# A change to a kernel

A Trainium2 kernel in raw Bass. Each change is traced through the code before it is run; then its result is given, and at the end why.

## The inputs

From the reference program:

~~~python
D_MODEL = 1024
BATCH = 1
SEQ = 2048
DEPTH = 1
DEC_BATCH = 8
DEC_SEQ = 4
PAST_LEN = 8192
PAGE_SIZE = 128
HEAD_DIM = 64
MIX_WIDTH = D_MODEL
ATTN_SCALE = HEAD_DIM ** -0.5
H_A = MIX_WIDTH // 4 // HEAD_DIM
HKV_A = H_A // 2
WIN_A = 128
H_C = MIX_WIDTH // 4 // HEAD_DIM
HKV_C = H_C
C_BRANCHES = ((128, 1), (512, 4), (2048, 16))
WIN_C_MAX = 2048
D_INNER_B = MIX_WIDTH // 2
SSM_HEAD_DIM = 64
H_B = D_INNER_B // SSM_HEAD_DIM
SSM_GROUPS = 2
D_STATE = 128
CONV_K = 4
CONV_DIM = D_INNER_B + 2 * SSM_GROUPS * D_STATE
SSD_CHUNK = 128
D_FF = 4 * D_MODEL
NUM_BUCKETS = 32
REL_MAX_DIST = 2048
BLOCK = 128
EPS = 1e-6
IN_SPLITS = (H_A * HEAD_DIM, HKV_A * HEAD_DIM, HKV_A * HEAD_DIM,
             H_C * HEAD_DIM, HKV_C * HEAD_DIM, HKV_C * HEAD_DIM,
             D_INNER_B, CONV_DIM, H_B)
IN_COLS = sum(IN_SPLITS)
kernel_name = "hymba_swa_ssd_dilated_decoder_step"
~~~

The reference program's inputs, by name, type and shape:

~~~text
x_prompt: float32 [1, 2048, 1024]
x_sample: float32 [8, 4, 1024]
cache_a_k: float32 [1, 8, 128, 2, 64]
cache_a_v: float32 [1, 8, 128, 2, 64]
cache_c_k: float32 [1, 8, 2048, 4, 64]
cache_c_v: float32 [1, 8, 2048, 4, 64]
state_ssm: float32 [1, 8, 8, 64, 128]
state_conv: float32 [1, 8, 3, 1024]
norm_mix_g: float32 [1, 1024]
w_in: float32 [1, 1024, 2824]
a_q_norm_g: float32 [1, 64]
a_k_norm_g: float32 [1, 64]
a_sinks: float32 [1, 4]
c_q_norm_g: float32 [1, 64]
c_k_norm_g: float32 [1, 64]
rel_bias: float32 [32, 8]
conv_w: float32 [1, 4, 1024]
conv_b: float32 [1, 1024]
dt_bias: float32 [1, 8]
a_log: float32 [1, 8]
d_skip: float32 [1, 8]
ssm_norm_g: float32 [1, 512]
w_out: float32 [1, 1024, 1024]
norm_mlp_g: float32 [1, 1024]
w_up: float32 [1, 1024, 4096]
w_down: float32 [1, 4096, 1024]
~~~

## The kernel

This version passes the check below. Parts that the changes do not touch are left out, as marked.

~~~python
from contextlib import ExitStack
import collections
import itertools
import math
import numpy as np
import concourse.bass as bass
from concourse import mybir
from concourse.alu_op_type import AluOpType as ALU
ACT = mybir.ActivationFunctionType
AX = mybir.AxisListType
F32 = mybir.dt.float32
F16 = mybir.dt.float16
BF16 = mybir.dt.bfloat16
P = 128
D = 1024
KT = D // P
SEQ, DEC_N, DEC_T = 2048, 8, 4
NS = DEC_N * DEC_T
TOK = SEQ + NS
NT = SEQ // P
HD = 64
# ... lines 22 to 28 left out
WS = 64.0
# ... lines 30 to 36 left out
class Alloc:
    def __init__(self, nc, ctx, stage, before=None):
        self.nc, self.ctx, self.stage, self.before = nc, ctx, stage, before
# ... lines 40 to 42 left out
    def sb(self, name, shape, dt=F32):
        return self.ctx.enter_context(self.nc.sbuf_tensor(f"{self.stage}_{name}", shape, dt))
    def ps(self, name, shape, dt=F32):
        return self.ctx.enter_context(self.nc.psum_tensor(f"{self.stage}_{name}", shape, dt))
    def sem(self, name):
        self.own.append(self.nc.alloc_semaphore(f"{self.stage}_{name}"))
        return self.own[-1]
    def sems(self, name, n):
        return [self.sem(f"{name}{i}") for i in range(n)]
# ... lines 52 to 64 left out
def spread(ap, shape):
    return ap.unsqueeze(len(ap.shape)).to_broadcast(shape)
def tokens(nc, io, before):
    with ExitStack() as ctx:
        a = Alloc(nc, ctx, "tok", before)
        BLOCKS = ((1024, 4, P), (SEQ, 1, NS), (1536, 4, P), (0, 4, P), (512, 4, P))
        NBK, SMP = len(BLOCKS), 1
        NTURN, NPROD, RW, RT = 2, 6, 4, 4
        u = a.sb("u", [P, 2, 2, KT, BW], F16)
        w_raw = a.sb("w_raw", [P, RW, TC])
        w_hi = a.sb("w_hi", [P, KT, TC], F16)
        w_lo = a.sb("w_lo", [P, KT, TC], F16)
        z_raw = a.sb("z_raw", [P, 2, 8, P])
# ... lines 78 to 83 stand in the diff
        ss = a.sb("ss", [P, 2, 4])
        rr = a.sb("rr", [P, 2, 4])
# ... lines 86 to 89 left out
        ident = a.sb("ident", [P, P])
        g_mix = a.sb("g_mix", [P, KT])
# ... lines 92 to 101 left out
        turned = [a.ps(f"turned{i}", [P, 512]) for i in range(NTURN)]
        prod = [a.ps(f"prod{i}", [P, 512]) for i in range(NPROD)]
        first_in, const_in, made, hot_in, lines_out, conv_in, conv_set, conv_kept, conv_out, g_ready = (
            a.sem(s) for s in ("first_in", "const_in", "made", "hot_in", "lines_out", "conv_in", "conv_set", "conv_kept", "conv_out", "g_ready"))
        w_in, x_in, z_in, z_out, u_out, tok_out = (
# ... lines 107 to 114 stand in the diff
            a.sem(s) for s in ("col_done", "col_taken", "tap", "conv_done", "silu_done", "col_out"))
        N_CONST = 6
        w_src = io["w_in"].rearrange("(k p) c -> p k c", p=P)
        def plan():
# ... lines 119 to 124 stand in the diff
                    yield "w", 0, k // 2, 0
# ... lines 126 to 142 stand in the diff
                        yield "prod", n, j, q
                        if todo and (j or q):
                            yield todo.pop(0)
                        if n == 2 and j < 3:
                            for i in range(8 + 3 * j + q, 9 + 3 * j + q):
                                if i < 16:
                                    yield "line", 0, i, 0
# ... lines 150 to 152 left out
        units = list(plan())
        tile_no, order, need, last_use = {}, {}, {}, {}
        counts = collections.Counter()
# ... lines 156 to 165 left out
        for kind, n, j, q in units:
# ... lines 167 to 173 left out
            elif kind == "prod":
                if q == 0:
                    tile_no[n, j] = len(tile_no)
                take_bank(("prod", n, j, q), taken)
            elif kind == "z":
                take_bank(("col", j), col_taken)
        def free(eng, *key):
# ... lines 181 to 188 stand in the diff
            return (512 * q, min(512, TC - 512 * q))
        with nc.Block() as block:
            @block.sync
            def _(sp):
                def load_x(n):
                    row, tiles, nt = BLOCKS[n]
# ... lines 195 to 200 stand in the diff
                        sp.wait_ge(wl_ready, k - RW + 1)
                    sp.dma_start(w_raw[:, k % RW, 0:QKV], w_src[:, k, 0:QKV]).then_inc(w_in[k % RW], 16)
                    sp.dma_start(w_raw[:, k % RW, QKV:TC], w_src[:, k, QKV + ZX:]).then_inc(w_in[k % RW], 16)
# ... lines 204 to 210 left out
                def store_u(n):
                    sp.wait_ge(ul_ready, turn_no[n, KT - 1] + 1)
# ... lines 213 to 218 stand in the diff
                    sp.wait_ge(tok_ready, t + 1)
                    sp.dma_start(io["tok"][row + j * P:row + j * P + nt, :], tok[0:nt, t % RT, :]).then_inc(tok_out[t % RT], 16)
# ... lines 221 to 225 left out
                sp.wait_ge(made, 1)
                sp.dma_start(table[0:32, :], io["rel_bias"]).then_inc(hot_in, 16)
                load_x(0)
# ... lines 229 to 234 stand in the diff
                for i, src in enumerate(("a_q_norm_g", "a_k_norm_g", "c_q_norm_g", "c_k_norm_g")):
# ... lines 236 to 242 left out
                store_line(0)
                store_line(1)
                last_tile = None
                for kind, n, j, q in units:
                    if kind == "prod" and q == 0:
                        if last_tile is None:
                            store_tok(0, 0)
                            store_tok(0, 1)
# ... lines 251 to 257 stand in the diff
                            store_u(n)
# ... lines 259 to 268 left out
                sp.dma_start(io["zs"].rearrange("(k p) t -> p k t", p=P)[:, :, SEQ:TOK], col_s[:, 0:4, :]).then_inc(col_out, 16)
                sp.dma_start(io["xc"].rearrange("(k p) t -> p k t", p=P)[:, :, SEQ:TOK], col_s[:, 4:12, :]).then_inc(col_out, 16)
                sp.wait_ge(conv_out, 16)
# ... lines 272 to 277 stand in the diff
                    sp.wait_ge(tok_out[i], 16 * len(range(i, 17, RT)))
            @block.gpsimd
            def _(pool):
                a.clear_last(pool)
                pool.memset(table[:, :], 1.0).then_inc(made, 1)
                pool.memset(eps[:, :], EPS).then_inc(made, 1)
# ... lines 284 to 289 left out
                for (n, j), t in tile_no.items():
                    nt = BLOCKS[n][2]
                    pool.wait_ge(head_scaled, t + 1)
                    pool.tensor_tensor(tok[0:nt, t % RT, 0:384], tok[0:nt, t % RT, 0:384], g_head[0:nt, 0:6, :].rearrange("p h d -> p (h d)"), ALU.mult)
                    pool.tensor_tensor(tok[0:nt, t % RT, 512:1024], tok[0:nt, t % RT, 512:1024],
                                       g_head[0:nt, 6:14, :].rearrange("p h d -> p (h d)"), ALU.mult).then_inc(tok_ready, 1)
# ... lines 296 to 298 left out
            def _(act):
                act.wait_ge(made, 2)
                act.preload_act_table_set("natural_log_exp_and_others")
                def rms(n):
# ... lines 303 to 309 stand in the diff
                    act.wait_ge(squared, tiles_before[n] + tiles)
                    act.activation(ss[0:nt, n % 2, 0:tiles], ss[0:nt, n % 2, 0:tiles], ACT.Ln, bias=eps[0:nt, :], scale=1.0 / D).then_inc(logged, 1)
                    act.wait_ge(logged, n + 1)
                    act.activation(rr[0:nt, n % 2, 0:tiles], ss[0:nt, n % 2, 0:tiles], ACT.Exp, scale=-0.5).then_inc(rms_ready, 1)
                def turn(n, k):
# ... lines 315 to 323 stand in the diff
                    bank, count = order["prod", n, j, q]
                    c0, w = cols(q)
# ... lines 326 to 328 left out
                    act.activation(tok[0:nt, t % RT, c0:c0 + w], bank[0:nt, 0:w], ACT.Copy, scale=1.0 / WS).then_inc(taken, 1)
                def heads(n, j):
                    t = tile_no[n, j]
                    nt = BLOCKS[n][2]
# ... lines 333 to 345 left out
                def col(c):
                    bank, _ = order["col", c]
# ... lines 348 to 350 left out
                    else:
                        act.activation(raw_s[:, c - 4, :, 3:7], bank[:, 0:NS].rearrange("p (n t) -> p n t", t=DEC_T), ACT.Copy,
                                       scale=1.0 / WS).then_inc(col_taken, 1)
                last_tile = last_z = None
                for kind, n, j, q in units:
                    if kind == "line" and j % 2:
                        act.wait_ge(line_done, j + 1)
                        if j >= 8:
# ... lines 359 to 367 stand in the diff
                        split_w(j)
# ... lines 369 to 385 left out
                    elif kind == "silu":
                        col(last_z)
                        heads(*last_tile)
                        act.wait_ge(conv_done, KT)
# ... lines 390 to 406 stand in the diff
                def head_sums(n, j):
                    t = tile_no[n, j]
                    nt = BLOCKS[n][2]
                    dve.wait_ge(taken, order["prod", n, j, 1][1])
                    if t:
                        dve.wait_ge(head_sum, t)
                    here = tok[0:nt, t % RT, :]
# ... lines 414 to 417 left out
                def head_scale(n, j):
                    t = tile_no[n, j]
                    nt = BLOCKS[n][2]
# ... lines 421 to 428 left out
                def conv(c):
# ... lines 430 to 435 left out
                    dst = col_s[:, c, :].rearrange("p (n t) -> p n t", t=DEC_T)
                    dve.tensor_scalar(dst, src[3], cw[:, k, 3:4], cb[:, k:k + 1], ALU.mult, ALU.add).then_inc(tap, 1)
                    for i in range(2):
                        dve.wait_ge(tap, 3 * k + i + 1)
                        dve.scalar_tensor_tensor(dst, src[i], cw[:, k, i:i + 1], dst, ALU.mult, ALU.add).then_inc(tap, 1)
                    dve.wait_ge(tap, 3 * k + 3)
                    dve.scalar_tensor_tensor(dst, src[2], cw[:, k, 2:3], dst, ALU.mult, ALU.add).then_inc(conv_done, 1)
                last_tile = last_z = None
                for kind, n, j, q in units:
                    if kind == "line" and j % 2 == 0:
                        dve.wait_ge(line_done, j + 1)
# ... lines 447 to 457 stand in the diff
                    elif kind == "pair":
# ... lines 459 to 462 left out
                    elif kind == "prod":
# ... lines 464 to 478 left out
            def _(pe):
# ... lines 480 to 492 stand in the diff
                    rows = slice(j * nt, (j + 1) * nt)
                    hi, lo = (u_of(n, part, k, BLOCKS[n][1] * nt)[:, rows] for part in range(2))
                    for i, (l, r) in enumerate(((hi, w_hi), (lo, w_hi), (hi, w_lo))):
                        last = pe.matmul(bank[0:nt, 0:w], l, r[:, k, c0:c0 + w], start=k == 0 and i == 0, stop=k == KT - 1 and i == 2, skip_group_check=True)
                    return last
                def pair():
                    for k in range(KT):
                        pe.wait_ge(ul_ready, turn_no[0, k] + 1)
# ... lines 501 to 524 left out
                for kind, n, j, q in units:
                    if kind == "line":
                        if j == 0:
                            pe.wait_ge(hot_in, 32)
                        free(pe, "line", j)
# ... lines 530 to 538 stand in the diff
                    elif kind == "prod":
                        one(n, j, q)
# ... lines 541 to 552 left out
def settle(nc, io, before):
    with ExitStack() as ctx:
        a = Alloc(nc, ctx, "settle", before)
        with nc.Block() as block:
            @block.gpsimd
            def _(pool):
# ... lines 559 to 561 left out
PIECES = (((0, 512),), ((512, 512),), ((1024, 512),), ((1536, 256), (1792, 288)))
NB = len(PIECES)
BW = 544
HF = 8
NDENSE, NSPARSE = 2, 6
def core(nc, io, before):
    with ExitStack() as ctx:
        a = Alloc(nc, ctx, "core", before)
        with ExitStack() as early:
            early.enter_context(nc.sbuf_tensor("core_pu", [P, 2, 2, KT, BW], F16))
            pu = before.left
            conv_raw = early.enter_context(nc.sbuf_tensor("core_conv_raw", [P, KT, 515], F32))
            col = early.enter_context(nc.sbuf_tensor("core_col", [P, 2, 4, 512], F32))
# ... lines 575 to 591 left out
        R, RW, AHEAD, XR = 5, 2, 2, 3
        ring = a.sb("ring", [P, R, 8, 2, P], F16)
        with ExitStack() as early:
            staged = early.enter_context(nc.sbuf_tensor("core_staged", [P, RW, 10 * P], F32))
        w_raw = [staged[:, i, 0:8 * P].rearrange("p (k c) -> p k c", c=P) for i in range(RW)]
        piece = a.sb("piece", [P, 10 * P])
# ... lines 598 to 606 stand in the diff
        sink = a.sb("sink", [P, 4])
        halo = a.sb("halo", [P, KT, 3])
        dense = [a.ps(f"dense{i}", [P, 512]) for i in range(NDENSE)]
        spare = [a.ps(f"spare{i}", [P, 512]) for i in range(NSPARSE)]
        kept_w = io["kept_w"]
# ... lines 612 to 619 stand in the diff
        y_done, y_act, y_dve, y_out, ys_out = a.sem("y_done"), a.sem("y_act"), a.sem("y_dve"), a.sems("y_out", 2), a.sem("ys_out")
        RQ, RK, RV, RO = 3, 3, 5, 4
# ... lines 622 to 632 left out
        turned, qk_hi, qk_ready, vh_ready, v_ready, s_done, top, maxed, neg_ready, p_ready, p_turned, hi_ready, lo_ready, o_done, o_ready = (
            a.sem(s) for s in ("turned", "qk_hi", "qk_ready", "vh_ready", "v_ready", "s_done", "top", "maxed", "neg_ready", "p_ready", "p_turned", "hi_ready",
                               "lo_ready", "o_done", "o_ready"))
# ... lines 636 to 657 left out
        rms = a.sb("rms", [P, 2, P])
# ... lines 659 to 667 left out
        yy_done, h_done, faded, state_ready, skipped, gated, sq_ready, g_done, g_log, rms_ready, m_ready, mh_ready, ml_ready = (
            a.sem(s) for s in ("yy_done", "h_done", "faded", "state_ready", "skipped", "gated", "sq_ready", "g_done", "g_log", "rms_ready", "m_ready",
                               "mh_ready", "ml_ready"))
# ... lines 671 to 720 left out
        pu_in, col_out = a.sems("pu_in", 2), a.sems("col_out", 2)
        col_done, col_taken, tap, conv_done, silu_done, conv_out, halo_set = (
            a.sem(s) for s in ("col_done", "col_taken", "tap", "conv_done", "silu_done", "conv_out", "halo_set"))
# ... lines 724 to 729 left out
        def width(b):
            return sum(w for _, w in PIECES[b])
        def pieces(b):
            return [(i, s - start(b), w) for i, (s, w) in enumerate(PIECES[b])]
# ... lines 734 to 839 left out
        units = list(plan())
        slot_of, slot_at, slot_free = {}, [], []
        order, bank_of, need, last_use = {}, {}, {}, {}
        counts = collections.Counter()
# ... lines 844 to 847 left out
        for kind, b, i, k in units:
# ... lines 849 to 857 left out
            if kind in ("out", "sum", "up", "down", "y", "tail"):
                for q, _, _ in pieces(b) if kind in ("out", "sum", "up", "down") else [(0, 0, 0)]:
                    order[kind, b, i, q] = counts[kind]
                    bank = counts["dense"] % NDENSE
                    bank_of[kind, b, i, q] = dense[bank]
                    counts[kind] += 1
                    counts["dense"] += 1
                    if kind in ("y", "tail"):
# ... lines 866 to 872 stand in the diff
            elif kind == "dt" and b:
# ... lines 874 to 931 left out
        y_no = {(kind, b, i): n + 1 for n, (kind, b, i) in enumerate((kind, b, i) for kind, b, i, _ in units if kind in ("y", "tail"))}
        y_count = {(b, i): n for n, (b, i) in enumerate((b, i) for kind, b, i, _ in units if kind == "y")}
        def free(eng, *key):
# ... lines 935 to 942 left out
        def raw_src(q):
# ... lines 944 to 946 left out
            if kind == "up":
# ... lines 948 to 950 left out
        def loads(q):
# ... lines 952 to 959 stand in the diff
                eng.wait_ge(y_out[y_count[b, i] % 2], 16 * (y_count[b, i] // 2))
            if kind == "tail" and i:
                eng.wait_ge(ys_out, 16)
# ... lines 963 to 968 left out
        with nc.Block() as block:
            @block.sync
            def _(sp):
# ... lines 972 to 994 left out
                def store_col(n, batch):
                    e = 3 * n + batch
                    sp.wait_ge(silu_done, e + 1)
                    dst = tiles_of[:, 4 * batch:4 * batch + 4, :] if batch < 2 else z_of
# ... lines 999 to 1022 left out
                        sp.dma_start(u[:, i, 2:6, 0:512], mix_of[i][:, 2:6, 0:512]).then_inc(mix_in, 16)
                def load_x(b, i):
# ... lines 1025 to 1036 stand in the diff
                    sp.dma_start(bias[:, BIAS_SLOT[kind], :, :], lines_at(io, kind, P - 1, [[LINE - 1, P], [P * LINE, 4], [1, 2 * P]])).then_inc(
                        bias_in[BIAS_SLOT[kind]], 16)
                def load_qkv(n):
                    kind, row, step, real, _ = att[n]
                    if n >= RQ:
                        sp.wait_ge(turned, n - RQ + 1)
# ... lines 1043 to 1046 left out
                def store_o(n):
                    kind, row, step, real, _ = att[n]
# ... lines 1049 to 1052 left out
                def load_chunk(c):
# ... lines 1054 to 1059 left out
                    cols = slice(c * P, (c + 1) * P)
# ... lines 1061 to 1274 left out
            def _(pool):
                a.clear_last(pool)
                pool.memset(dt_x[:, NT, :], 0.0).then_inc(ss_pool, 1)
                pool.memset(ones[:, :], 1.0).then_inc(made, 1)
                pool.memset(eps[:, :], EPS).then_inc(made, 1)
                pool.memset(v_hi[:, :, :, HD], 1.0).then_inc(made, 1)
                pool.memset(v_lo[:, :, :, HD], 0.0).then_inc(made, 1)
                pool.memset(state[:, 0, :], 0.0).then_inc(made, 1)
# ... lines 1283 to 1290 stand in the diff
                    pool.wait_ge(qkv_in[n % RQ], 16 * (n // RQ + 1))
# ... lines 1292 to 1342 left out
            def _(act):
# ... lines 1344 to 1350 left out
                def take_col(n, i):
                    bank = bank_of["col", n, i]
                    act.wait_ge(col_done, 12 * n + i + 1)
                    if i < KT:
# ... lines 1355 to 1362 left out
                        dst = conv_raw[:, i, 3:515]
                    else:
# ... lines 1365 to 1367 left out
                        dst = col[:, e % 2, i - KT, :]
                    act.activation(dst, bank[:, :], ACT.Copy, scale=1.0 / WS).then_inc(col_taken, 1)
                def silu(n, batch):
                    e = 3 * n + batch
                    if batch < 2:
                        act.wait_ge(conv_done, KT * n + 4 * batch + 4)
                    else:
                        act.wait_ge(col_taken, 12 * n + 12)
                    here = col[:, e % 2, :, :]
                    act.activation(here, here, ACT.Silu).then_inc(silu_done, 1)
                    act.preload_act_table_set("natural_log_exp_and_others")
# ... lines 1379 to 1393 stand in the diff
                                act.wait_ge(r2_ready, order["up", b - 1, 31, len(PIECES[b - 1]) - 1] + 1)
                            dst = ssum
                        else:
# ... lines 1397 to 1403 stand in the diff
                        act.wait_ge(total_done, n + 1)
                        act.activation(rs[:, off:off + w], bank_of["sum", b, 0, q][:, 0:w], ACT.Ln, bias=eps[:, :], scale=1.0 / D).then_inc(total_log, 1)
                    act.wait_ge(total_log, order["sum", b, 0, len(PIECES[b]) - 1] + 1)
                    w = width(b)
                    act.activation(rs[:, 0:w], rs[:, 0:w], ACT.Exp, scale=-0.5).then_inc(rs_ready, 1)
                    for i in range(KT):
                        act.wait_ge(un_ready, KT * b + i + 1)
                        act.activation(u[:, 0, i, 0:w], r2[:, i % 2, 0:w], ACT.Copy).then_inc(uh_ready, 1)
                def up(b, f):
# ... lines 1413 to 1575 left out
            def _(dve):
                def split(q):
                    if q < len(slot_at) and raw(q):
                        n = raw_no[q]
# ... lines 1580 to 1585 stand in the diff
                    def low(i):
                        dve.wait_ge(uh_ready, KT * b + i + 1)
                        dve.tensor_tensor(u[:, 1, i, 0:w], r2[:, i % 2, 0:w], u[:, 0, i, 0:w], ALU.subtract).then_inc(ul_ready, 1)
                    for i in range(KT):
                        if b or i >= 2:
                            dve.wait_ge(ul_ready, KT * b + i - 1)
                        dve.scalar_tensor_tensor(r2[:, i % 2, 0:w], h[:, i, 0:w], g[:, i:i + 1], rs[:, 0:w], ALU.mult, ALU.mult).then_inc(un_ready, 1)
                        if i:
                            low(i - 1)
                    low(KT - 1)
                def up(b, f):
# ... lines 1597 to 1605 left out
                def down(b, i):
                    for q, off, w in pieces(b):
# ... lines 1608 to 1611 left out
                        here = h[:, i % KT, off:off + w]
                        dve.scalar_tensor_tensor(here, bank_of["down", b, i, q][:, 0:w], HS * HS / WS, here, ALU.mult, ALU.add).then_inc(down_added, 1)
# ... lines 1614 to 1870 left out
                def sampled(kind, n, j):
# ... lines 1872 to 1913 left out
                    elif kind == "se":
# ... lines 1915 to 1924 left out
                        dve.tensor_tensor(so_lo[:, :, :], so[:, :, :], so_hi[:, :, :], ALU.subtract).then_inc(smp_step, 1)
                def turn(t):
                    dve.wait_ge(jh_ready, t + 1)
                    dve.tensor_tensor(j_lo[:, :, :], spare[2][:, :].rearrange("p (a c) -> p a c", c=P), j_hi[:, :, :], ALU.subtract).then_inc(jl_ready, 1)
                for kind, b, i, k in units:
# ... lines 1930 to 1936 stand in the diff
                    elif kind == "up":
                        up(b, i)
                    elif kind == "down":
                        down(b, i)
# ... lines 1941 to 1959 left out
            def _(pe):
# ... lines 1961 to 1970 left out
                def thrice(bank, w, k, hi, lo, first, last):
                    for j, (part, s) in enumerate(((0, hi), (0, lo), (1, hi))):
                        ins = pe.matmul(bank, w[:, k, part, :], s, start=first and j == 0, stop=last and j == 2, skip_group_check=True)
                    return ins
                def channels(n, i, half):
# ... lines 1976 to 1979 left out
                    w_s = weights("col", n, i)
                    for kk in range(4 * half, 4 * half + 4):
                        last = thrice(bank_of["col", n, i][:, :], w_s, kk, pu[:, n % 2, 0, kk, 0:512], pu[:, n % 2, 1, kk, 0:512], kk == 0, kk == KT - 1)
                    if half:
# ... lines 1984 to 2001 stand in the diff
                        bank = begin("sum", b, 0, q)
                        pe.wait_ge(summed, (KT - 1) * (b + 1))
                        pe.matmul(bank[:, 0:w], ones[:, 0:P], ssum[:, off:off + w], start=True, stop=True).then_inc(total_done, 1)
                def up(b, f):
                    if f == 0:
                        side = [(0, *piece) for piece in pieces(b)] if len(pieces(b)) == NDENSE else [(j, *pieces(b)[0]) for j in range(NDENSE)]
# ... lines 2008 to 2018 left out
                    w_s = weights("up", b, f)
# ... lines 2020 to 2024 left out
                def down(b, i):
                    w_s = weights("down", b, i)
# ... lines 2027 to 2286 left out
                for kind, b, i, k in units:
# ... lines 2288 to 2309 left out
                    elif kind == "turn":
                        turn(b)
                    elif kind in ("sq", "split", "sk", "sx", "sv", "se"):
                        sampled(kind, b, i)
    return a
# ... lines 2315 to 2320 stand in the diff
def bucket(d):
# ... lines 2322 to 2381 left out
    io = {k: nc.dram_tensor(f"in_{k}", v.shape, mybir.dt.from_np(v.dtype), kind="ExternalInput").ap() for k, v in arrays.items()}
    for k, shape in OUTS.items():
        io[k] = nc.dram_tensor(f"out_{k}", shape, F32, kind="ExternalOutput").ap()
    for k, (shape, dt) in SCRATCH.items():
        io[k] = nc.dram_tensor(f"scratch_{k}", shape, dt).ap()
# ... lines 2387 to 2393 left out
    last, prompt, sample = slice(SEQ - WIN, SEQ), slice(0, SEQ), slice(SEQ, TOK)
# ... lines 2395 to 2403 left out
~~~

## The check

Each version is built for the chip and then run in the instruction-level simulator with its race detector on. The run must end, and the outputs must be finite and agree with the reference within bounds. A version can fail by a data race, a semaphore race, a deadlock, NaN or inf, wrong values, a read of memory that it has not written, or a refusal by the build. The simulator fills memory that was never written with NaN and refuses most reads of bytes that still belong to an earlier tile. The race detector takes semaphore waits and drains, with what follows from them, as order. Queue order serves between TensorE's matmuls and transposes, except in the row-tile case below; on another engine it does not order a compute instruction's write after an earlier compute instruction's read, whatever the distance. It also counts as data races, when nothing orders them, two engines on one PSUM bank and 32-partition quadrant, reads included; two matmuls from different row tiles of one tiling mode into one bank and quadrant; and two Pool instructions in which different Q7 cores both read or both write the same 16 partitions, the cores being counted from each operand's start partition. A wait on an engine's compute instruction covers its earlier compute instructions. Most reads of SBUF or PSUM bytes last written under another tensor's name are refused, padding included.

## Change 1, to the kernel above

~~~diff
--- before.py
+++ after.py
@@ -78,6 +78,9 @@
         z_w = a.sb("z_w", [P, 2, 8, 2, P], F16)
         x = a.sb("x", [P, 2, 4, D])
         junk = a.sb("junk", [P, D], BF16)
+        xs = a.sb("xs", [P, 2, 512])
+        un = a.sb("un", [P, 2, 512])
+        rb = a.sb("rb", [P, 512])
         u_s = a.sb("u_s", [P, 2, KT, NS], F16)
         tok = a.sb("tok", [P, RT, TC])
         sq = a.sb("sq", [P, 14, HD])
@@ -107,8 +110,10 @@
             a.sems("w_in", RW), [a.sems(f"x_in{i}", 4) for i in range(2)], a.sems("z_in", 2), a.sems("z_out", 2), a.sems("u_out", 2), a.sems("tok_out", RT))
         wh_ready, wl_ready, zh_ready, zl_ready = (a.sem(s) for s in ("wh_ready", "wl_ready", "zh_ready", "zl_ready"))
         line_done, line_dve, line_act = a.sem("line_done"), a.sem("line_dve"), a.sem("line_act")
-        squared, logged, rms_ready, normed, turn_done, uh_ready, ul_ready, us_ready = (
-            a.sem(s) for s in ("squared", "logged", "rms_ready", "normed", "turn_done", "uh_ready", "ul_ready", "us_ready"))
+        squared, logged, rms_ready, turn_done, uh_ready, ul_ready, us_ready = (
+            a.sem(s) for s in ("squared", "logged", "rms_ready", "turn_done", "uh_ready", "ul_ready", "us_ready"))
+        spread_done, rb_ready, xs_ready, un_ready, xs_out = (
+            *(a.sem(s) for s in ("spread_done", "rb_ready", "xs_ready", "un_ready")), a.sems("xs_out", 2))
         prod_done, taken, head_sq, head_sum, head_log, head_rms, head_scaled, tok_ready = (
             a.sem(s) for s in ("prod_done", "taken", "head_sq", "head_sum", "head_log", "head_rms", "head_scaled", "tok_ready"))
         col_done, col_taken, tap, conv_done, silu_done, col_out = (
@@ -119,6 +124,7 @@
             for i in range(8):
                 yield "line", 0, i, 0
             yield "rms", 0, 0, 0
+            yield "spread", 0, 0, 0
             for k in range(KT):
                 yield "turn", 0, k, 0
                 if k % 2:
@@ -126,17 +132,20 @@
             for k in range(4, KT):
                 yield "w", 0, k, 0
             yield "pair", 0, 0, 0
-            todo = [("rms", 1, 0, 0)] + [("turn", 1, k, 0) for k in range(KT)] + [("rms", 2, 0, 0)] + [("turn", 2, k, 0) for k in range(KT)] + [("rms", 3, 0, 0)]
+            todo = [("rms", 1, 0, 0), ("rms", 2, 0, 0), None, ("spread", 1, 0, 0)] + [("turn", 1, k, 0) for k in range(KT)]
+            todo += [("spread", 2, 0, 0)] + [("turn", 2, k, 0) for k in range(KT)] + [("rms", 3, 0, 0)]
             for n, j in [(0, 2), (0, 3), (1, 0)]:
                 for q in range(3):
                     yield "prod", n, j, q
                     for _ in range(3 if n == 0 else 2):
                         if todo:
-                            yield todo.pop(0)
+                            unit = todo.pop(0)
+                            if unit:
+                                yield unit
             assert not todo
             c = 0
             for n in range(2, NBK):
-                todo = [("turn", n + 1, k, 0) for k in range(KT)] if n + 1 < NBK else []
+                todo = [("spread", n + 1, 0, 0)] + [("turn", n + 1, k, 0) for k in range(KT)] if n + 1 < NBK else []
                 todo += [("rms", n + 2, 0, 0)] if n + 2 < NBK else []
                 for j in range(4):
                     for q in range(3):
@@ -181,8 +190,21 @@
             if key in need:
                 eng.wait_ge(*need[key])
         turn_no = {(n, k): i for i, (n, k) in enumerate((n, k) for kind, n, k, _ in units if kind == "turn")}
+        turned_no = {(kind, n, k): i for i, (kind, n, k) in enumerate((kind, n, k) for kind, n, k, _ in units if kind in ("turn", "spread"))}
+        turned_as = list(turned_no)
         u_no = {n: i for i, n in enumerate(n for n in range(NBK) if n != SMP)}
         tiles_before = {n: sum(BLOCKS[i][1] for i in range(n)) for n in range(NBK)}
+        def turned_free(eng, kind, n, k):
+            i = turned_no[kind, n, k] - NTURN
+            if i >= 0:
+                was, m, j = turned_as[i]
+                if was == "spread":
+                    eng.wait_ge(rb_ready, m + 1)
+                else:
+                    eng.wait_ge(xs_ready, turn_no[m, j] + 1)
+                    eng.wait_ge(un_ready, turn_no[m, j] + 1)
+        def x_loads(n, j):
+            return 16 * sum(1 for i in range(n % 2, n + 1, 2) if BLOCKS[i][1] > j)
         def u_of(n, part, k, w):
             return u_s[:, part, k, 0:w] if n == SMP else u[:, u_no[n] % 2, part, k, 0:w]
         def cols(q):
@@ -195,6 +217,7 @@
                     for j in range(tiles):
                         if n >= 2:
                             sp.wait_ge(turn_done, turn_no[n - 2, KT - 1] + 1)
+                            sp.wait_ge(squared, tiles_before[n - 1])
                         sp.dma_start(x[0:nt, n % 2, j, :], io["x"][row + j * P:row + j * P + nt, :]).then_inc(x_in[n % 2][j], 16)
                 def load_w(k):
                     if k >= RW:
@@ -213,6 +236,11 @@
                     s = BLOCKS[n][0]
                     for part in range(2):
                         sp.dma_start(io["u"][part, :, :, s:s + 512], u[:, u_no[n] % 2, part, :, 0:512]).then_inc(u_out[u_no[n] % 2], 16)
+                def store_x(n, k):
+                    i = turn_no[n, k]
+                    s, w = BLOCKS[n][0], BLOCKS[n][1] * BLOCKS[n][2]
+                    sp.wait_ge(xs_ready, i + 1)
+                    sp.dma_start(io["xt"][:, k, s:s + w], xs[:, i % 2, 0:w]).then_inc(xs_out[i % 2], 16)
                 def store_tok(n, j):
                     t = tile_no[n, j]
                     row, _, nt = BLOCKS[n]
@@ -229,6 +257,9 @@
                 sp.dma_start(ident[:, :], io["ident"]).then_inc(first_in, 16)
                 sp.dma_start(g_mix[:, :], io["norm_mix_g"]).then_inc(first_in, 16)
                 for k in range(KT):
+                    if k >= RW:
+                        store_x(0, 2 * (k - RW))
+                        store_x(0, 2 * (k - RW) + 1)
                     load_w(k)
                 load_x(1)
                 load_x(2)
@@ -251,7 +282,10 @@
                         else:
                             store_tok(*last_tile)
                         last_tile = (n, j)
-                    elif kind == "turn" and n and j == KT - 1:
+                    elif kind == "turn" and n:
+                        store_x(n, j)
+                        if j < KT - 1:
+                            continue
                         if n + 2 < NBK:
                             load_x(n + 2)
                         if n != SMP and u_no[n] < 2:
@@ -272,6 +306,7 @@
                 sp.wait_ge(col_out, 32)
                 sp.wait_ge(lines_out, 64)
                 for i in range(2):
+                    sp.wait_ge(xs_out[i], 16 * len(turn_no) // 2)
                     sp.wait_ge(z_out[i], 16 * 6)
                     sp.wait_ge(u_out[i], 32)
                 for i in range(RT):
@@ -303,7 +338,7 @@
                     _, tiles, nt = BLOCKS[n]
                     for j in range(tiles):
                         t = tiles_before[n] + j
-                        act.wait_ge(x_in[n % 2][j], 16 * sum(1 for i in range(n % 2, n + 1, 2) if BLOCKS[i][1] > j))
+                        act.wait_ge(x_in[n % 2][j], x_loads(n, j))
                         if t:
                             act.wait_ge(squared, t)
                         act.activation(junk[0:nt, :], x[0:nt, n % 2, j, :], ACT.Square, accum_out=ss[0:nt, n % 2, j:j + 1]).then_inc(squared, 1)
@@ -315,9 +350,19 @@
                     i = turn_no[n, k]
                     w = BLOCKS[n][1] * BLOCKS[n][2]
                     act.wait_ge(turn_done, i + 1)
+                    if i >= 2:
+                        act.wait_ge(xs_out[i % 2], 16 * (i // 2))
+                    act.activation(xs[:, i % 2, 0:w], turned[turned_no["turn", n, k] % NTURN][:, 0:w], ACT.Copy).then_inc(xs_ready, 1)
                     if n != SMP and u_no[n] >= 2 and k == 0:
                         act.wait_ge(u_out[u_no[n] % 2], 32)
-                    act.activation(u_of(n, 0, k, w), turned[i % NTURN][:, 0:w], ACT.Copy, scale=g_mix[:, k:k + 1]).then_inc(uh_ready, 1)
+                    act.wait_ge(un_ready, i + 1)
+                    act.activation(u_of(n, 0, k, w), un[:, i % 2, 0:w], ACT.Copy).then_inc(uh_ready, 1)
+                def give_factors(n):
+                    w = BLOCKS[n][1] * BLOCKS[n][2]
+                    act.wait_ge(spread_done, n + 1)
+                    if n:
+                        act.wait_ge(un_ready, turn_no[n - 1, KT - 1] + 1)
+                    act.activation(rb[:, 0:w], turned[turned_no["spread", n, 0] % NTURN][:, 0:w], ACT.Copy).then_inc(rb_ready, 1)
                 def take(n, j, q):
                     t = tile_no[n, j]
                     nt = BLOCKS[n][2]
@@ -359,9 +404,9 @@
                             act.wait_ge(lines_out, 32)
                         act.activation(line[:, j // 4 % 2, j % 4, :], order["line", j][0][:, 0:LINE], ACT.Copy).then_inc(line_act, 1)
                     elif kind == "rms":
-                        if n == 0:
-                            act.wait_ge(first_in, 32)
                         rms(n)
+                    elif kind == "spread":
+                        give_factors(n)
                     elif kind == "turn":
                         turn(n, j)
                     elif kind == "w":
@@ -390,17 +435,24 @@
                         act.activation(col_s[:, :, :], col_s[:, :, :], ACT.Silu).then_inc(silu_done, 1)
             @block.vector
             def _(dve):
-                def norm(n):
-                    _, tiles, nt = BLOCKS[n]
-                    dve.wait_ge(rms_ready, n + 1)
-                    for j in range(tiles):
-                        dve.tensor_scalar(x[0:nt, n % 2, j, :], x[0:nt, n % 2, j, :], rr[0:nt, n % 2, j:j + 1], None, ALU.mult).then_inc(normed, 1)
+                def low(n, k):
+                    i = turn_no[n, k]
+                    w = BLOCKS[n][1] * BLOCKS[n][2]
+                    dve.wait_ge(uh_ready, i + 1)
+                    dve.tensor_tensor(u_of(n, 1, k, w), un[:, i % 2, 0:w], u_of(n, 0, k, w), ALU.subtract).then_inc(ul_ready, 1)
                 def turn(n, k):
                     i = turn_no[n, k]
                     w = BLOCKS[n][1] * BLOCKS[n][2]
-                    dve.wait_ge(uh_ready, i + 1)
-                    dve.scalar_tensor_tensor(u_of(n, 1, k, w), turned[i % NTURN][:, 0:w], g_mix[:, k:k + 1], u_of(n, 0, k, w),
-                                             ALU.mult, ALU.subtract).then_inc(ul_ready, 1)
+                    dve.wait_ge(turn_done, i + 1)
+                    dve.wait_ge(rb_ready, n + 1)
+                    if i >= 2:
+                        dve.wait_ge(ul_ready, i - 1)
+                    dve.scalar_tensor_tensor(un[:, i % 2, 0:w], turned[turned_no["turn", n, k] % NTURN][:, 0:w], g_mix[:, k:k + 1], rb[:, 0:w],
+                                             ALU.mult, ALU.mult).then_inc(un_ready, 1)
+                    if k:
+                        low(n, k - 1)
+                    if k == KT - 1:
+                        low(n, k)
                 def split_w(k):
                     dve.wait_ge(wh_ready, k + 1)
                     dve.scalar_tensor_tensor(w_lo[:, k, :], w_raw[:, k % RW, :], WS, w_hi[:, k, :], ALU.mult, ALU.subtract).then_inc(wl_ready, 1)
@@ -447,11 +499,9 @@
                         if j >= 8:
                             dve.wait_ge(lines_out, 32)
                         dve.tensor_copy(line[:, j // 4 % 2, j % 4, :], order["line", j][0][:, 0:LINE]).then_inc(line_dve, 1)
-                    elif kind == "rms":
-                        if n == 0:
+                    elif kind == "turn":
+                        if n == j == 0:
                             dve.wait_ge(first_in, 32)
-                        norm(n)
-                    elif kind == "turn":
                         turn(n, j)
                     elif kind == "w":
                         split_w(j)
@@ -480,13 +530,20 @@
                 def turn(n, k):
                     i = turn_no[n, k]
                     _, tiles, nt = BLOCKS[n]
-                    if i >= NTURN:
-                        pe.wait_ge(ul_ready, i - NTURN + 1)
+                    turned_free(pe, "turn", n, k)
                     for j in range(tiles):
                         if k == 0:
-                            pe.wait_ge(normed, tiles_before[n] + j + 1)
-                        last = pe.transpose(turned[i % NTURN][:, j * nt:(j + 1) * nt], x[0:nt, n % 2, j, k * P:(k + 1) * P], ident[0:nt, 0:nt])
+                            pe.wait_ge(x_in[n % 2][j], x_loads(n, j))
+                        last = pe.transpose(turned[turned_no["turn", n, k] % NTURN][:, j * nt:(j + 1) * nt], x[0:nt, n % 2, j, k * P:(k + 1) * P], ident[0:nt, 0:nt])
                     last.then_inc(turn_done, 1)
+                def spread_factors(n):
+                    _, tiles, nt = BLOCKS[n]
+                    turned_free(pe, "spread", n, 0)
+                    pe.wait_ge(rms_ready, n + 1)
+                    for j in range(tiles):
+                        last = pe.matmul(turned[turned_no["spread", n, 0] % NTURN][:, j * nt:(j + 1) * nt], rr[0:nt, n % 2, j:j + 1].to_broadcast([nt, P]),
+                                         ident[0:nt, 0:nt], start=True, stop=True)
+                    last.then_inc(spread_done, 1)
                 def thrice(bank, n, j, k, q):
                     nt = BLOCKS[n][2]
                     c0, w = cols(q)
@@ -530,9 +587,11 @@
                         head, i = j % 4 if j < 4 else 4 + j % 4, max(j // 4 - 1, 0)
                         pe.matmul(order["line", j][0][:, 0:LINE], table[:, head:head + 1].to_broadcast([33, P]), hot[:, i * LINE:(i + 1) * LINE],
                                   start=True, stop=True).then_inc(line_done, 1)
+                    elif kind == "spread":
+                        if n == 0:
+                            pe.wait_ge(first_in, 32)
+                        spread_factors(n)
                     elif kind == "turn":
-                        if n == j == 0:
-                            pe.wait_ge(first_in, 32)
                         turn(n, j)
                     elif kind == "pair":
                         pair()
@@ -598,9 +657,8 @@
         with ExitStack() as early:
             soft = early.enter_context(nc.sbuf_tensor("core_soft", [P, 10 * P], F32))
         halves = a.sb("halves", [P, 2, 10 * P], F16)
-        x = a.sb("x", [P, XR, 5, P])
+        x = a.sb("x", [P, XR, BW])
         ident = a.sb("ident", [P, P])
-        ident_w = a.sb("ident_w", [P, P])
         ones = a.sb("ones", [P, 256])
         g = a.sb("g", [P, KT])
         eps = a.sb("eps", [P, 1])
@@ -612,8 +670,8 @@
         const_in, ident_in, taps_in, made, mix_in = (a.sem(s) for s in ("const_in", "ident_in", "taps_in", "made", "mix_in"))
         raw_in, ring_in, kept, x_in = a.sems("raw_in", RW), a.sems("ring_in", R), a.sems("kept", R), a.sems("x_in", XR)
         hi_split, lo_split = a.sem("hi_split"), a.sem("lo_split")
-        out_done, out_sq, summed, total_done, total_log, rs_ready = (
-            a.sem(s) for s in ("out_done", "out_sq", "summed", "total_done", "total_log", "rs_ready"))
+        out_done, out_added, out_sq, summed, total_done, total_log, rs_ready = (
+            a.sem(s) for s in ("out_done", "out_added", "out_sq", "summed", "total_done", "total_log", "rs_ready"))
         un_ready, uh_ready, ul_ready = a.sem("un_ready"), a.sem("uh_ready"), a.sem("ul_ready")
         up_done, r_ready, r2_ready, rh_ready, rl_ready, down_done, down_added = (
             a.sem(s) for s in ("up_done", "r_ready", "r2_ready", "rh_ready", "rl_ready", "down_done", "down_added"))
@@ -866,7 +924,7 @@
                         counts["act" if i % 2 else "dve"] += 1
                         free = (y_act, counts["act"]) if i % 2 else (y_dve, counts["dve"])
                     else:
-                        free = ({"out": out_sq, "sum": total_log, "up": r_ready, "down": down_added}[kind], counts[kind])
+                        free = ({"out": out_added, "sum": total_log, "up": r_ready, "down": down_added}[kind], counts[kind])
                     claim((kind, b, i, q), f"dense{bank}", *free)
                 if kind in ("out", "up", "down"):
                     slot_free.append(({"out": out_done, "up": up_done, "down": down_done}[kind], counts[kind]))
@@ -952,8 +1010,6 @@
             return sum(1 for j in range(q % R, q + 1, R) if not raw(j))
         def stores(q):
             return sum(1 for j in range(q % R, q + 1, R) if raw(j))
-        def tiles(b, off, w):
-            return [(t, t * P - off, min(P, width(b) - t * P)) for t in range(off // P, -(-(off + w) // P))]
         def y_at(eng, kind, b, i):
             eng.wait_ge(y_done, y_no[kind, b, i])
             if kind == "y" and y_count[b, i] >= 2:
@@ -1025,12 +1081,9 @@
                     n = KT * b + i
                     if n >= XR:
                         bb, ii = (n - XR) // KT, (n - XR) % KT
-                        sp.wait_ge(out_done, order["out", bb, ii, len(PIECES[bb]) - 1] + 1)
+                        sp.wait_ge(out_added, order["out", bb, ii, len(PIECES[bb]) - 1] + 1)
                     s, w = start(b), width(b)
-                    cols = slice(i * P, (i + 1) * P)
-                    sp.dma_start(x[:, n % XR, 0:4, :], io["x"][s:s + 512, cols].rearrange("(t p) c -> p t c", p=P)).then_inc(x_in[n % XR], 16)
-                    if w > 512:
-                        sp.dma_start(x[0:w - 512, n % XR, 4, :], io["x"][s + 512:s + w, cols]).then_inc(x_in[n % XR], 16)
+                    sp.dma_start(x[:, n % XR, 0:w], io["xt"][:, i, s:s + w]).then_inc(x_in[n % XR], 16)
                 def load_bias(kind):
                     if kind == 0:
                         sp.wait_ge(top, 16)
@@ -1283,8 +1336,6 @@
                 pool.memset(conv_raw[:, :, 0:3], 0.0).then_inc(halo_set, 1)
                 pool.wait_ge(taps_in, 32)
                 pool.tensor_scalar(cw_last[:, :], cw[:, :, 3], 1.0 / WS, None, ALU.mult).then_inc(halo_set, 1)
-                pool.wait_ge(ident_in, 16)
-                pool.tensor_scalar(ident_w[:, :], ident[:, :], WS, None, ALU.mult).then_inc(made, 1)
                 pool.wait_ge(made, 1)
                 def split_v(n):
                     kind, _, _, real, _ = att[n]
@@ -1379,15 +1430,7 @@
                 def out(b, i):
                     for q, off, w in pieces(b):
                         n = order["out", b, i, q]
-                        bank = bank_of["out", b, i, q]
-                        act.wait_ge(out_done, n + 1)
-                        if b:
-                            act.wait_ge(y_done, y_no["y", b - 1, i])
-                        if b == i == 0:
-                            act.wait_ge(conv_done, KT * 4)
-                            for j in range(2):
-                                act.wait_ge(col_out[j], 16 * 6)
-                        act.activation(h[:, i, off:off + w], bank[:, 0:w], ACT.Copy, scale=1.0 / WS)
+                        act.wait_ge(out_added, n + 1)
                         if i == 0:
                             if b and q == 0:
                                 act.wait_ge(total_done, order["sum", b - 1, 0, len(PIECES[b - 1]) - 1] + 1)
@@ -1397,7 +1440,7 @@
                             if q == 0 and i >= 3:
                                 act.wait_ge(summed, (KT - 1) * b + i - 2)
                             dst = r[:, i % 2, :]
-                        act.activation(dst[:, off:off + w], bank[:, 0:w], ACT.Square, scale=1.0 / WS).then_inc(out_sq, 1)
+                        act.activation(dst[:, off:off + w], h[:, i, off:off + w], ACT.Square).then_inc(out_sq, 1)
                 def norm(b):
                     for q, off, w in pieces(b):
                         n = order["sum", b, 0, q]
@@ -1580,6 +1623,19 @@
                         dve.wait_ge(hi_split, n + 1)
                         dve.scalar_tensor_tensor(ring[:, q % R, :, 1, :], w_raw[n % RW], WS, ring[:, q % R, :, 0, :],
                                                  ALU.mult, ALU.subtract).then_inc(lo_split, 1)
+                def out(b, i):
+                    for q, off, w in pieces(b):
+                        n = order["out", b, i, q]
+                        if b:
+                            dve.wait_ge(y_done, y_no["y", b - 1, i])
+                        if b == i == 0:
+                            dve.wait_ge(conv_done, KT * 4)
+                            for j in range(2):
+                                dve.wait_ge(col_out[j], 16 * 6)
+                        dve.wait_ge(x_in[(KT * b + i) % XR], 16 * ((KT * b + i) // XR + 1))
+                        dve.wait_ge(out_done, n + 1)
+                        dve.scalar_tensor_tensor(h[:, i, off:off + w], bank_of["out", b, i, q][:, 0:w], 1.0 / WS, x[:, (KT * b + i) % XR, off:off + w],
+                                                 ALU.mult, ALU.add).then_inc(out_added, 1)
                 def norm(b):
                     w = width(b)
                     dve.wait_ge(rs_ready, b + 1)
@@ -1930,7 +1986,9 @@
                     if kind in ("out", "up", "down"):
                         for j in range(AHEAD + 1) if kind == "out" and b == i == 0 else (AHEAD,):
                             split(slot_of[kind, b, i] + j)
-                    if kind == "sum":
+                    if kind == "out":
+                        out(b, i)
+                    elif kind == "sum":
                         norm(b)
                     elif kind == "col" and k and i < KT:
                         conv(b, i)
@@ -1984,18 +2042,13 @@
                         last.then_inc(col_done, 1)
                 def out(b, i):
                     if i == 0:
-                        pe.wait_ge(made, 6)
+                        pe.wait_ge(made, 5)
                         pe.wait_ge(mix_in, 32 * (b + 3))
-                    n = KT * b + i
-                    here = [KT * bb + ii for bb in range(b + 1) for ii in range(KT) if KT * bb + ii <= n and (KT * bb + ii) % XR == n % XR]
-                    pe.wait_ge(x_in[n % XR], 16 * sum(2 if j // KT == NB - 1 else 1 for j in here))
                     w_s = weights("out", b, i)
                     for q, off, w in pieces(b):
                         bank = begin("out", b, i, q)
-                        for j, (t, at, rows) in enumerate(tiles(b, off, w)):
-                            pe.matmul(bank[:, at:at + rows], x[0:rows, n % XR, t, :], ident_w[0:rows, 0:rows], start=j == 0, stop=False, skip_group_check=True)
                         for kk in range(KT):
-                            last = thrice(bank[:, 0:w], w_s, kk, u[:, 0, kk, off:off + w], u[:, 1, kk, off:off + w], False, kk == KT - 1)
+                            last = thrice(bank[:, 0:w], w_s, kk, u[:, 0, kk, off:off + w], u[:, 1, kk, off:off + w], kk == 0, kk == KT - 1)
                         last.then_inc(out_done, 1)
                 def total(b):
                     for q, off, w in pieces(b):
@@ -2315,6 +2368,7 @@
 def build(nc, io):
     io["u"] = nc.dram_tensor("scratch_u", (2, P, KT, SEQ), F16).ap()
     io["kept_w"] = nc.dram_tensor("scratch_kept_w", (84, P, 8 * 2 * P), F16).ap()
+    io["xt"] = nc.dram_tensor("scratch_xt", (P, KT, TOK), F32).ap()
     last = None
     for stage in (tokens, settle, core):
         last = stage(nc, io, last)
~~~

### Trace

1. The hunks, in order.
- New SBUF in `tokens`: `xs [P,2,512]`, `un [P,2,512]`, `rb [P,512]`, all fp32.
- Semaphores: `normed` goes. `spread_done`, `rb_ready`, `xs_ready`, `un_ready`, `xs_out[2]` come.
- Plan: a `spread` unit before the turns of each block. `rms` 2 moves before `spread` 1.
- Helpers: `turned_no` numbers turns and spreads together over the two `turned` banks. `turned_free` and `x_loads` are new.
- SP: `load_x` also waits `squared`. `store_x` sends `xs` to `io["xt"]`. The final waits include `xs_out`.
- ACT: `turn` copies `turned` to `xs`, then `un` to the high half of `u`. `give_factors` fills `rb`.
- DVE: `norm` goes. `turn` makes `un` from `turned`, and `low` makes the low half.
- PE: `turn` transposes raw `x`. `spread_factors` multiplies a broadcast `rr` column by the identity.
- Core: `x` becomes `[P,XR,BW]`, `ident_w` goes, `out_added` comes, the residual add moves to DVE, ACT squares from `h`, and `made` drops from 6 to 5.
- `build`: DRAM `xt` of `(P,KT,TOK)`.

2. Plan and bank numbering. For block 0, `spread` is 0 and turns k=0..7 are 1..8, so the spread takes `turned[0]`, turn (0,0) takes `turned[1]`, and turn (0,1) takes `turned[0]`. Block 1 has spread 9 and turns 10..17. There are 40 turns, so each `xs_out` gets 20 stores, and `16 * len(turn_no) // 2` is 320. The counts agree.

3. Reuse of `turned` by PE. Turn (0,1) has number 2 and looks at number 0, a spread: it waits `rb_ready >= 1`. Turn (0,2) has number 3 and looks at number 1, turn (0,0): it waits `xs_ready >= 1` and `un_ready >= 1`. Spread 1 (number 9) looks at number 7, turn (0,6): `xs_ready >= 7` and `un_ready >= 7`. Both readers of a turn are covered before the bank is overwritten.

4. Factors. Is `rr` finished before PE reads it? PE waits `rms_ready >= n + 1`. Is a slot of `rr` overwritten too soon? `rms(2)` writes slot 0 on ACT after `give_factors(0)`, which waited `spread_done >= 1`, and that increment is on the last matmul of spread 0. `rms(3)` writes slot 1 after `give_factors(1)` in the same way. The product puts `rr[t]` on all 128 partitions at column t, the right layout for `rb`. The stationary operand is a broadcast column, a form `pe.matmul(... table[...].to_broadcast([33, P]) ...)` already has. `rb` is overwritten only after `un_ready >= turn_no[n-1, 7] + 1`.

5. Two engines read the bank of a turn. For turn (0,0), i=0, ACT runs
`act.wait_ge(turn_done, i + 1)` and then `act.activation(xs[:, i % 2, 0:w], turned[...][:, 0:w], ACT.Copy).then_inc(xs_ready, 1)`.
DVE runs `dve.wait_ge(turn_done, i + 1)`, `dve.wait_ge(rb_ready, n + 1)`, and then `dve.scalar_tensor_tensor(un[...], turned[...][:, 0:w], g_mix..., rb[:, 0:w], ...)`.
Both address `turned[1]`, all 128 partitions, 512 columns. Is there an edge between the two reads?

6. From ACT to DVE: DVE would need `xs_ready >= 1`, and no DVE line waits on `xs_ready`. Its waits are `turn_done >= 1` from PE, `rb_ready >= 1` and `first_in`. `rb_ready` is incremented by `give_factors(0)`, which ACT issues before the `xs` copy, so it says nothing of that copy. From DVE to ACT: ACT waits `un_ready >= 1`, but that line stands after the `xs` copy and guards only `u_of(n, 0, k, w)`. Neither read is ordered before the other.

7. Can a later trip supply the missing edge? At i=1, DVE has finished turn 0 and ACT waits `turn_done >= 2`. Bank `turned[0]` is read by both on the same pattern. At i=2, DVE adds `ul_ready >= 1` and has executed `low(0,0)` and its `uh_ready >= 1` wait by the end of turn 1. ACT increments `uh_ready` to 1 in its turn 0, before `xs` copy 2. That orders ACT's turn 0, not turn 2. A middle turn, i=20, and the last, i=39, have the same waits shifted, so the pair stays open throughout. The earlier code had DVE wait `uh_ready >= i + 1` before reading `turned`, which ordered it after ACT's read of the bank; that wait moved into `low`, which reads only SBUF.

8. Is it a fault for two reads? The Trainium skill's PSUM page counts ScalarE-read with VectorE-read on one bank and 32-partition quadrant as a collision, with wrong data on the chip, and the check counts reads too. The pair is therefore a race from the first turn.

9. Other SBUF edges in `tokens`. `un` slot i%2: DVE overwrites at i after `ul_ready >= i - 1`, that is `low(i-2)`, which itself waited for ACT's read through `uh_ready`. `xs` slot: ACT waits `xs_out[i % 2] >= 16 * (i // 2)`, the slot's earlier stores. `x` slots: `load_x(2)` waits `turn_done` of block 0's last turn and `squared >= tiles_before[1] = 4`, both readers of block 0.

10. Does SP deadlock in the first loop? `store_x(0,0)` and `(0,1)` stand before `load_w(4)`, and need `xs_ready` 1 and 2. Those need `x` of block 0, loaded earlier, and `rb`. Turn (0,2) on ACT needs `xs_out[0] >= 16`, from store 0, already issuable. `load_w(5)` waits `wl_ready >= 2`, from `w` 1, which follows turn (0,3) in the plan; turn 3 needs store 1, issued before. Turn 6 needs store 4, issued at k=6 after `load_w(5)`. No cycle. Later SP interleaving with `store_tok` depends partly on omitted ACT lines.

11. Space grows by 4096 + 4096 + 2048 = 10240 bytes per partition in `tokens`; several shapes are omitted, so the total cannot be formed. In core, `x` goes from 2560 to 2176 bytes per slot and `ident_w` frees 512.

12. Core. `xt` is written at `[:, k, s:s + w]` for every block, including columns 2048..2079, and `tokens` ends on `xs_out >= 320`. DVE `out` waits `x_in[(8b+i)%3] >= 16*((8b+i)//3+1)`, one load per slot turn. The PE's first matmul now has `start=kk == 0` with `j == 0`. The bank is freed on `out_added`, and ACT reads `h` after `out_added >= n + 1`. `made` has one increment fewer, and 5 matches the five memsets printed. `load_x` waits `out_added`, the only reader of `x`. No fault appears here.

13. Weighing. The unordered ACT and DVE reads of one `turned` bank occur at all 40 turns and do not rest on any omitted line inside these functions. They come in the first stage, at turn (0,0), before anything in core. Since both engines are released by the same `turn_done`, the overlap is also likely in time. The forecast is a data race on a PSUM bank; the unformed space total is the lesser risk.

Verdict before the run: it fails with a data race (chance of passing: 3 in 100).

### Result

The version failed with a data race.

~~~text
PsumBankConflict: PSUM bank conflict (core 0): DVE READ(tok_turned1) and the earlier Activation READ(tok_turned1) both use PSUM bank 1, partitions 0-31, and nothing orders them: the earlier instruction is Activation instruction #12 and engine DVE is only synchronized with Activation instructions through #11.
Prior Instruction I-416 : ACT Activation wait:S[tok_turn_done]>=1 out=[dt.float32@tok_xs_set:[[1024, 128], [1, 512]]] in=[dt.float32@tok_turned1_set:[[512, 128], [1, 512]], 0, 1, 0] func=ActivationFunctionType.Copy  update:S[tok_xs_ready]++1
Current Instruction I-976 : DVE TensorScalarPtr wait:S[tok_rb_ready]>=1 out=[dt.float32@tok_un_set:[[1024, 128], [1, 512]]] in=[dt.float32@tok_turned1_set:[[512, 128], [1, 512]], dt.float32@tok_g_mix_set:[[8, 128], [1, 1]], dt.float32@tok_rb_set:[[512, 128], [1, 512]]] op0=AluOpType.mult reverse0=False op1=AluOpType.mult reverse1=False apply_transpose=False is_tensor_scalar_addr=False is_scalar_tensor_tensor=True is_tensor_tensor_scan=False negate_second_output=False  update:S[tok_un_ready]++1
~~~

## Trying a fix

Steps 5 to 7 found it. I-416 is ACT's copy of `tok_turned1` into `xs`, I-976 is DVE's product from that bank into `un`. DVE has covered Activation only through #11, while the copy is #12, because `rb_ready` precedes it and no DVE line waits for `xs_ready`.

~~~diff
--- before.py
+++ after.py
@@ -445,4 +445,5 @@
                     w = BLOCKS[n][1] * BLOCKS[n][2]
                     dve.wait_ge(turn_done, i + 1)
+                    dve.wait_ge(xs_ready, i + 1)
                     dve.wait_ge(rb_ready, n + 1)
                     if i >= 2:
~~~

ACT increments `xs_ready` with the copy itself, before it waits for `un_ready`, so the new wait orders all 40 pairs without a cycle between ACT and DVE. The spread banks and core's `out` banks have one reader each. The main risk is hidden behind this fault: `store_x` follows `store_tok` on SP, and turn (1,7) needs the store of turn (1,5). If the left-out ACT lines scale a tile's heads late, that deadlocks. A pass is more likely. Chance of passing: 70 in 100.

The patched version deadlocked.

~~~text
DeadlockException: Deadlock detected!
simulate(): machine quiescent with 22 timeline(s) still parked — deadlock:
  core 0 I-1117: parked on SemWait { wait: SyncWait { sync_type: semaphore, id: 148, ant_name: Some("tok_xs_ready"), wait_mode: sem_ge_imm, wait_value: Some(16), wait_reg: None }, receive_overhead_ns: 11 }
  core 0 I-143: parked on SemWait { wait: SyncWait { sync_type: semaphore, id: 159, ant_name: Some("tok_tok_ready"), wait_mode: sem_ge_imm, wait_value: Some(3), wait_reg: None }, receive_overhead_ns: 0 }
  core 0 I-1918: parked on SemWait { wait: SyncWait { sync_type: semaphore, id: 148, ant_name: Some("tok_xs_ready"), wait_mode: sem_ge_imm, wait_value: Some(16), wait_reg: None }, receive_overhead_ns: 12 }
[cut]
~~~

### A second try, on top of the first

The race is gone; a deadlock it hid now shows. I-1117 and I-1918 wait for `xs_ready` 16, the copy of turn (1,7), number 15. Before that copy ACT waits `xs_out[1] >= 112`, the store of turn (1,5). SP queues that store behind `store_tok(0, 2)`, issued at unit prod (0,3,0): I-143, waiting for `tok_ready` 3. The plan puts turns (1,5) to (1,7) right after that unit; the left-out ACT and DVE branches likely finish tile (0,2)'s heads at prod (0,3,1) or (0,3,2). The cycle comes from the change putting `store_x` into SP's unit order. SP must not wait for a unit later than its own when work up to that unit needs a store that SP has queued behind the wait, so the token store belongs at q == 2. The message is cut after three timelines.

~~~diff
--- before.py
+++ after.py
@@ -276,5 +276,5 @@
                 last_tile = None
                 for kind, n, j, q in units:
-                    if kind == "prod" and q == 0:
+                    if kind == "prod" and q == 2:
                         if last_tile is None:
                             store_tok(0, 0)
~~~

The stores of turns (1,5) to (1,7) are now issued before SP waits for tile (0,2), so `xs_ready` can reach 16. Each tile is still stored once, in the same order. With `RT = 4`, the store of tile t-4 is issued during tile t-3, before take t needs the slot. The risks are heads finished even later in left-out lines, and in core the dropped pool wait on `ident_in`, which may have ordered a reader of `ident` through `made`. Chance of passing: 75 in 100.

The patched version passed the check.

The run confirms the wait and the later token store together under the check, not on a chip; the move was never tested alone. The patch cures both faults. It gives up the overlap of ACT's and DVE's reads of a turn's bank, and issues token stores later. That heads finish at prod (0,3,1) or (0,3,2) was a guess at left-out lines. "`during tile t-3`" is false for t = 4: `store_tok(0, 0)` comes in tile number 2.

## Why change 1 failed

The deciding rule is in the check and in the Trainium skill's PSUM page: two engines on one bank and quadrant need an order, reads included. Before the change DVE waited `uh_ready >= i + 1` before touching `turned`, which placed it after ACT's read. That page measured ScalarE-read against VectorE-read raising `PSUM_COLLISION` with wrong data, so a chip would be harmed where the reads overlap; that overlap was not run here.

The second fault has its own rule: SP works through its waits in program order, so a store that frees a buffer may not stand behind a wait whose producer needs that buffer. Before the change ACT's copies of turns (1,5) to (1,7) waited for no store of SP.

The trace in hindsight. The forecast was right, by the real cause. Steps 5 and 6 decided it, and they hold. Recounted against the code: 40 turns, 20 stores on each `xs_out` making 320, bank 1 for turn (0,0), 10240 bytes of growth, five printed `made` memsets. The patched version keeps the core changes and the three new buffers, which settles step 11's doubt on space for the check.

It also keeps the first loop's `store_x` order, which step 10 traced. That step left the later interleaving with `store_tok` open, and there the race had hidden a deadlock. The trace did not name it as a fault; the forecast of the first try did, as a risk.

To carry over. When a change gives a PSUM bank a second reader on another engine, look for a wait that orders the two reads against each other, since a shared wait on the producer leaves them open to a bank collision. When a wait moves to a later helper, check which earlier access it used to order. When new stores that free a buffer join an engine's queue, check that no earlier wait in that queue depends on work behind that buffer.
